# A change to a kernel

A Trainium2 kernel in raw Bass for eight cores. Each change is traced through the code before it is run; then its result is given, and at the end why.

## The inputs

From the reference program:

~~~python
D_MODEL = 2048
BATCH = 4
SEQ = 4096
DEPTH = 1
N_ATTN_HEADS = 8
HEAD_DIM = 128
ATTN_WIDTH = N_ATTN_HEADS * HEAD_DIM
POOL_WINDOWS = (2, 4, 8, 16)
N_POOL_GROUPS = len(POOL_WINDOWS)
POOL_GROUP_WIDTH = 256
POOL_WIDTH = N_POOL_GROUPS * POOL_GROUP_WIDTH
N_BRANCHES = 2
IN_WIDTH = 3 * ATTN_WIDTH + POOL_WIDTH + N_BRANCHES * D_MODEL
D_FF = 5632
CONV_WIDTH = 3
PLE_DIM = 256
Q_BLOCK = 128
EPS = 1e-6
kernel_name = "hybrid_stickbreak_pool_convffn_layer"
def setup_inputs(seed: int = 0) -> dict:
    key = jax.random.key(seed)
    ks = jax.random.split(key, 20)
    f32 = jnp.float32
    def w(k, shape, fan_in):
        return jax.random.normal(k, shape, f32) * (fan_in ** -0.5)
    def gain(k, shape):
        return 1.0 + 0.02 * jax.random.normal(k, shape, f32)
    return {
        "x": jax.random.normal(ks[0], (BATCH, SEQ, D_MODEL), f32),
        "p": jax.random.normal(ks[1], (DEPTH, BATCH, SEQ, PLE_DIM), f32),
        "norm_mix_pre": gain(ks[2], (DEPTH, D_MODEL)),
        "w_in": w(ks[3], (DEPTH, D_MODEL, IN_WIDTH), D_MODEL),
        "w_attn_branch": w(ks[4], (DEPTH, ATTN_WIDTH, D_MODEL), ATTN_WIDTH),
        "w_pool_group": w(ks[5], (DEPTH, N_POOL_GROUPS, POOL_GROUP_WIDTH, POOL_GROUP_WIDTH), POOL_GROUP_WIDTH),
        "pool_scale": gain(ks[6], (DEPTH, POOL_WIDTH)),
        "w_pool_branch": w(ks[7], (DEPTH, POOL_WIDTH, D_MODEL), POOL_WIDTH),
        "w_out": w(ks[8], (DEPTH, D_MODEL, D_MODEL), D_MODEL),
        "norm_mix_post": gain(ks[9], (DEPTH, D_MODEL)),
        "norm_ffn_pre": gain(ks[10], (DEPTH, D_MODEL)),
        "w_up": w(ks[11], (DEPTH, D_MODEL, 2 * D_FF), D_MODEL),
        "conv_w": w(ks[12], (DEPTH, CONV_WIDTH, 2 * D_FF), CONV_WIDTH),
        "conv_b": 0.01 * jax.random.normal(ks[13], (DEPTH, 2 * D_FF), f32),
        "w_down": w(ks[14], (DEPTH, D_FF, D_MODEL), D_FF),
        "norm_ffn_post": gain(ks[15], (DEPTH, D_MODEL)),
        "w_ple": w(ks[16], (DEPTH, PLE_DIM, D_MODEL), PLE_DIM),
        "w_ple_gate": w(ks[17], (DEPTH, D_MODEL, D_MODEL), D_MODEL),
        "norm_ple_post": gain(ks[18], (DEPTH, D_MODEL)),
    }
~~~

## The kernel

This version passes the check below. Parts that the changes do not touch are left out, as marked.

~~~python
import numpy as np
import contextlib
import concourse.bass as bass
import concourse.mybir as mybir
from concourse.bass_utils import run_bass_kernel_spmd
F32 = mybir.dt.float32
BF16 = mybir.dt.bfloat16
U8 = mybir.dt.uint8
AF = mybir.ActivationFunctionType
ALU = mybir.AluOpType
D = 2048
NH = 8
# ... lines 13 to 17 left out
SLOT = 4096
NSLOT = 4
NKV = 6
# ... lines 21 to 24 left out
KB = 1024
# ... lines 26 to 29 left out
WEIGHTS = {
# ... lines 31 to 41 left out
CHUNKS = {name: chunks_of(name) for name in WEIGHTS}
# ... lines 43 to 58 left out
    def mark(self, *key, by=1):
        self.n += by
        self.value[key] = self.n
        return by
    def at(self, *key):
        return self.value.get(key, 1) if self.h is None else self.value[key]
class Idle:
    def then_inc(self, h, n):
        return self
    def wait_ge(self, h, v):
        return None
# ... lines 70 to 77 left out
    def v(self, a=0, b=None):
        return self.ap[:, a:self.n if b is None else b]
def units_of(t):
    return [(h, c, b, 128 * b if c == 2 * t + 1 else 0)
            for h in range(NH) for c in range(2 * t + 1, -1, -1) for b in (3, 2, 1, 0)]
# ... lines 83 to 102 left out
    for key, w in keys:
# ... lines 104 to 118 left out
    for key, n in keys:
# ... lines 120 to 122 left out
def steps_in_kv():
# ... lines 124 to 126 left out
    late = [(("k", 7, h), 2) for h in range(5, 8)] + [(("v", 7, jj, cg), 2) for cg in range(2) for jj in range(4)]
# ... lines 128 to 131 left out
def build_program():
    nc = bass.Bass("TRN2", target_bir_lowering=False)
    dt_in = lambda name, shape: nc.dram_tensor(name, shape, F32, kind="ExternalInput").ap()
    internal = lambda name, shape, dt: nc.dram_tensor(name, shape, dt, kind="Internal").ap()
# ... lines 136 to 143 left out
    gains = dt_in("gains", [5, D])
# ... lines 145 to 152 left out
    scr = {name: internal("ws_" + name, [len(CHUNKS[name]), 128, SLOT], BF16) for name in WEIGHTS if name not in "kv"}
    for name in extra:
        scr[name] = internal("es_" + name, [128, extra[name]], BF16)
    scr["pT"] = internal("es_pT", [4, 128, 1024], BF16)
    with contextlib.ExitStack() as es:
        SBT = es.enter_context(nc.sbuf_tensor("SB", [128, SB_BYTES], U8))
        PS = es.enter_context(nc.psum_tensor("PS", [128, 8 * 512], F32))
# ... lines 160 to 167 left out
        gbc = alloc(D, F32)
# ... lines 169 to 182 left out
        def at(lo, nelem, dt):
            assert lo + nelem * (4 if dt == F32 else 2) <= SB_BYTES, lo
            return Buf(SBT, lo, nelem, dt)
# ... lines 186 to 197 left out
        r_y = base + 64 * KB
        r_a = r_y + 44 * KB
        xr = [at(r_xr, D, F32), at(r_xr + 8 * KB, D, F32), at(r_a + 28 * KB, D, F32)]
# ... lines 201 to 205 left out
        tcg = [at(r_y + i * 2 * KB, 512, F32) for i in range(6)]
        tcv = [at(r_y + (12 + i * 2) * KB, 512, F32) for i in range(6)]
        sga = [at(r_y + i * 2 * KB, 512, F32) for i in range(5)]
        sgb = [at(r_y + (10 + i * 2) * KB, 512, F32) for i in range(5)]
        tt = [at(r_y + (20 + i * 2) * KB, 512, F32) for i in range(5)]
        mh = at(r_y + 20 * KB, 7 * 512, BF16)
# ... lines 212 to 218 stand in the diff
        pgT = at(r_a + 16 * KB, 8 * 512, BF16)
        yh = at(r_a + 16 * KB, D, F32)
        wpg = at(r_a + 24 * KB, 2048, BF16)
        xns = [at(r_a + 24 * KB, D, BF16), at(r_a + 28 * KB, D, BF16)]
        pmat = at(r_a + 36 * KB, PM_N * 128, BF16)
        gbc2 = at(r_a + 36 * KB, D, F32)
        actT = at(r_a, NFC * 512, BF16)
        x2T = at(r_a, 16 * 512, BF16)
        wple = at(r_a + 16 * KB, 4096, BF16)
        pT = at(r_a + 24 * KB, 1024, BF16)
# ... lines 229 to 231 left out
        def sig(name):
            s = Sig(name)
            sigs.append(s)
            return s
        c_mats, c_cols, c_masks, mh_in = sig("mats_in"), sig("cols_in"), sig("masks_in"), sig("halo_masks_in")
        wk_in = [sig("wk_in%d" % i) for i in range(4)]
        wv_in = [sig("wv_in%d" % i) for i in range(4)]
        wq_in = [sig("wq_in%d" % i) for i in range(4)]
        ht_out, ht_in, hth_in = sig("ht_out"), sig("ht_in"), sig("hth_in")
        kept = [sig("kept%d" % i) for i in range(NSLOT)]
# ... lines 242 to 248 stand in the diff
        k_out, v_out = sig("k_out"), sig("v_out")
        pmat_in, wpg_in = sig("pmat_in"), sig("wpg_in")
        p_in, wple_in = sig("p_in"), sig("wple_in")
        x1_out = [sig("x1_out%d" % j) for j in range(4)]
        x2_out = [sig("x2_out%d" % j) for j in range(4)]
        y_out = [sig("y_out%d" % j) for j in range(4)]
        tr_pe, mm_pe, z_pe, cum_pe, av_pe = sig("tr_pe"), sig("mm_pe"), sig("z_pe"), sig("cum_pe"), sig("av_pe")
        sq_act, rstd_act, tr_act, ev_act = sig("sq_act"), sig("rstd_act"), sig("tr_act"), sig("ev_act")
        e_act, l_act, a_act, ln_act = sig("e_act"), sig("l_act"), sig("a_act"), sig("ln_act")
        tap_act, gelu_act, copy_act = sig("tap_act"), sig("gelu_act"), sig("copy_act")
        ms_dve, norm_dve, tr_dve, ev_dve = sig("ms_dve"), sig("norm_dve"), sig("tr_dve"), sig("ev_dve")
        sum_dve, o_dve, conv_dve, act_dve = sig("sum_dve"), sig("o_dve"), sig("conv_dve"), sig("act_dve")
        res_dve, red_dve, mul_dve, edge_dve = sig("res_dve"), sig("red_dve"), sig("mul_dve"), sig("edge_dve")
        def bank(b, lo=0, hi=512):
            return PS[:, b * 512 + lo:b * 512 + hi]
        def col(c, n=1):
            return small.v(c, c + n)
        def w3(buf, name, ci):
            nk, cw = CHUNKS[name][ci][1], WEIGHTS[name][5]
            return buf.v(0, nk * cw).rearrange("p (k c) -> p k c", c=cw)
        BANK, EMPTIED, IN_BANK, SLOT_AT, RING = {}, {}, {}, {}, []
        walk = {"first": True, "bank": 0}
        STEPS = {}
        for _t in range(3):
            STEPS.update(steps_before(_t))
        STEPS.update(steps_in_kv())
        def pe_bank(pe, key, emptier, *ekey):
            if walk["first"]:
                BANK[key] = walk["bank"] % NDENSE
                walk["bank"] += 1
                EMPTIED[key] = IN_BANK.get(BANK[key])
                IN_BANK[BANK[key]] = (emptier, ekey)
            if EMPTIED[key]:
                s, k = EMPTIED[key]
                pe.wait_ge(s.h, s.at(*k))
            return BANK[key]
        def pe_slot(pe, t, name, ci, *last):
            if walk["first"]:
                SLOT_AT[t, name, ci] = len(RING)
                RING.append((name, ci, last, t))
            r = SLOT_AT[t, name, ci]
            landed = (cast_in if is_cast(name, ci, t) else ring_in)[r % NSLOT]
            pe.wait_ge(landed.h, landed.at(r))
            return w3(ring[r % NSLOT], name, ci)
        def advance(bg, key, half=None):
# ... lines 294 to 595 left out
        def pe_o(pe, t):
            pe.wait_ge(ev_dve.h, ev_dve.at(*(("mixh", 3) if t == 0 else ("mix", t, 15))))
            for cg in range(4):
                last = ("oh", cg) if t == 0 else ("o", t, cg, 3)
                ws = [pe_slot(pe, t, "o", 2 * cg + i, *last) for i in range(2)]
                for j in range(4):
                    if j == 2 and t < 3:
                        pe_tr(pe, ("s1", t + 1), cg, xns[cg % 2], norm_dve, ("s1", t + 1), cg)
                    b = pe_bank(pe, ("o", t, cg, j), ev_dve, "o", t, cg, j)
                    pe_form_b(pe, b, mxT, 512, j, ws).then_inc(mm_pe.h, mm_pe.mark("o", t, cg, j))
                if t == 0:
                    b = pe_bank(pe, ("oh", cg), ev_dve, "oh", cg)
                    pe_form_b(pe, b, mxTh, 128, 0, ws).then_inc(mm_pe.h, mm_pe.mark("oh", cg))
        def pe_ffn(pe, t, bg):
            for j in range(4):
                advance(bg, ("first", t, j))
                pe_tr(pe, ("f", t), j, xny[j], norm_dve, ("f", t), j)
            if t == 0:
                pe_tr(pe, ("f", t), 4, xnh, norm_dve, ("f", t), 4)
# ... lines 615 to 632 left out
            for cg in range(4):
                for ksi in range(6):
                    ci = cg * 6 + ksi
                    ks, nk, _ = CHUNKS["d"][ci]
                    w = pe_slot(pe, t, "d", ci, "dk", t, cg, ksi, 3)
                    if cg == 0:
                        pe.wait_ge(act_dve.h, act_dve.at(t, ks + nk - 1))
                    for j in range(4):
                        advance(bg, ("dk", t, cg, ksi, j))
                        b = pe_bank(pe, ("d", t, cg, j), ev_dve, "d", t, cg, j) if ksi == 0 else BANK["d", t, cg, j]
                        for k in range(nk):
                            ins = pe.matmul(bank(b), actT.v((ks + k) * 512 + j * 128, (ks + k) * 512 + (j + 1) * 128), w[:, k, :],
                                            start=(ksi == 0 and k == 0), stop=(ksi == 5 and k == nk - 1), skip_group_check=True)
                        ins.then_inc(mm_pe.h, mm_pe.mark("dk", t, cg, ksi, j))
        def pe_ple(pe, t, bg):
            for j in range(4):
                advance(bg, ("fill", t, j))
# ... lines 650 to 655 left out
            for cg in range(4):
                ws = [pe_slot(pe, t, "pgate", 2 * cg + i, "pgate", t, cg, 3) for i in range(2)]
                for j0 in (0, 2):
                    for j in (j0, j0 + 1):
                        b = pe_bank(pe, ("pgate", t, cg, j), ev_act, "pgate", t, cg, j)
                        pe_form_b(pe, b, x2T, 512, j, ws).then_inc(mm_pe.h, mm_pe.mark("pgate", t, cg, j))
# ... lines 662 to 758 left out
        def act_s1_norm(act, t, j, xi, xnb, before):
            tag = ("s1", t)
            act.wait_ge(xr_in[xi].h, xr_in[xi].at(tag, j))
            for s, key in before:
                act.wait_ge(s.h, s.at(*key))
            act.activation(out=xnb.v(), in_=xr[xi].v(), func=AF.Square, accum_out=col(j)).then_inc(
                sq_act.h, sq_act.mark(tag, j))
            act_rstd(act, tag, j, 16 + j, 8 + j)
        def act_q(act, t, i):
# ... lines 768 to 772 left out
            act.activation(out=qo.v(i * 512, (i + 1) * 512), in_=bank(BANK["q", t, i]), func=AF.Copy, scale=QSCALE).then_inc(
                ev_act.h, ev_act.mark("q", t, i))
        def act_kv_load(act, t, g, h, c):
            G = GBASE[t] + g
            if G >= NKV:
                act.wait_ge(av_pe.h, av_pe.at(LAST_UNIT[G - NKV]))
            act.dma_start(out=kvr[G % NKV].v(), in_=KVs[h, c]).then_inc(kvr_in[G % NKV].h, kvr_in[G % NKV].mark(G, by=16))
        LAST_UNIT = {}
        for t_ in (0, "h", 1, 2, 3):
            if t_ == "h":
# ... lines 783 to 798 stand in the diff
                    act.wait_ge(cum_pe.h, cum_pe.at(U))
                    if U >= 3:
                        act.wait_ge(av_pe.h, av_pe.at(U - 3))
                    if i >= 3 and i % 4 == 2 and (i - 3) // 4 + NKV < len(groups):
                        act_kv_load(act, t, (i - 3) // 4 + NKV, *groups[(i - 3) // 4 + NKV])
# ... lines 804 to 819 left out
        def act_halo_attention(act):
            units = HALO_UNITS
            n = len(units)
            for s in range(n + 3):
                if s == 0:
                    act.wait_ge(k_out.h, k_out.at(6))
                    act.wait_ge(v_out.h, v_out.at(6))
# ... lines 827 to 843 left out
        def act_s3(act, t, bg):
# ... lines 845 to 880 left out
            for M in range(4):
                for name, sg, user in (("ga", sga, "ab"), ("gp", sgb, "mix")):
                    for i in range(4):
# ... lines 884 to 886 left out
                        if M:
                            act.wait_ge(ev_dve.h, ev_dve.at(user, t, m - 4))
                        elif t:
                            act.wait_ge(res_dve.h, res_dve.at("p", t - 1, 3))
                        act.activation(out=sg[i].v(), in_=bank(BANK[name, t, m]), func=AF.Sigmoid).then_inc(
                            ev_act.h, ev_act.mark(name, t, m))
                    if t == 0:
                        act.wait_ge(mm_pe.h, mm_pe.at(name + "h", M, 1))
                        if M:
                            act.wait_ge(ev_dve.h, ev_dve.at(user + "h", M - 1))
                        act.activation(out=sg[4].v(), in_=bank(BANK[name + "h", M]), func=AF.Sigmoid).then_inc(
                            ev_act.h, ev_act.mark(name + "h", M))
        def act_sumsq(act, src_sig, skey, piece, c, *mark):
            act.wait_ge(src_sig.h, src_sig.at(*skey))
            act.wait_ge(sq_act.h, sq_act.n)
            act.activation(out=gsq.v(), in_=piece, func=AF.Square, accum_out=col(c)).then_inc(sq_act.h, sq_act.mark(*mark))
        def act_o(act, t):
            tag = ("s1", t + 1)
            for cg in range(4):
                if t < 3:
# ... lines 907 to 910 left out
                    else:
                        before = [(norm_dve, (tag, cg - 2)), (tr_pe, (tag, cg - 2, 1))]
                    act_s1_norm(act, t + 1, cg, cg % 2, xns[cg % 2], before)
# ... lines 914 to 925 stand in the diff
                    act_q(act, t + 1, 2 * j + 1)
                act.wait_ge(res_dve.h, res_dve.at("o", t, j))
                act.activation(out=(xny[j] if j < 4 else xnh).v(), in_=xr[XSLOT[j]].v(), func=AF.Square,
                               accum_out=col(j)).then_inc(sq_act.h, sq_act.mark(("f", t), j))
                act_rstd(act, ("f", t), j, 16 + j, 8 + j)
        def act_ffn(act, t, bg):
            act.wait_ge(res_dve.h, res_dve.at("o", t, 3))
# ... lines 933 to 954 left out
                            gelu_act.h, gelu_act.mark(t, f))
            for cg in range(4):
                for ksi in range(6):
# ... lines 958 to 965 stand in the diff
                advance(bg, ("fill", t, j))
                act.wait_ge(res_dve.h, res_dve.at("d", t, j))
                act.activation(out=xny[j].v(), in_=xr[XSLOT[j]].v(), func=AF.Copy).then_inc(copy_act.h, copy_act.mark(t, j))
# ... lines 969 to 971 left out
            late = []
            for cg in range(4):
                for j0 in (0, 2):
                    for j in (j0, j0 + 1):
                        n = cg * 4 + j
                        act.wait_ge(mm_pe.h, mm_pe.at("pgate", t, cg, j))
                        if n >= 4:
                            act.wait_ge(mul_dve.h, mul_dve.at(t, (n - 4) // 4, j))
                        act.activation(out=sgp[j].v(), in_=bank(BANK["pgate", t, cg, j]), func=AF.Sigmoid).then_inc(
# ... lines 981 to 984 left out
                    late = [(cg, j0), (cg, j0 + 1)]
# ... lines 986 to 998 left out
        XSLOT = (0, 1, 2, 0, 1)
# ... lines 1000 to 1115 left out
        def dve_s3(dve, t, bg):
# ... lines 1117 to 1119 left out
            for cc in range(1, 8, 2):
                advance(bg, ("pl", t, cc - 1))
                dve.wait_ge(mm_pe.h, mm_pe.at("pl", t, cc))
                dve.tensor_copy(plT.v(cc * 512, (cc + 1) * 512), bank(BANK["pl", t, cc])).then_inc(
# ... lines 1124 to 1129 left out
            for M in range(4):
# ... lines 1131 to 1135 left out
                for i in range(4):
                    m = 4 * M + i
                    dve_gated(dve, "pb", "gp", (t, m), (t, m), (t, m), sgb[i], sgb[i], None)
                    dve.wait_ge(ev_dve.h, ev_dve.at("pb", t, m))
                    dve.tensor_tensor(out=mxT.v(m * 512, (m + 1) * 512), in0=sgb[i].v(), in1=tt[i].v(),
                                      op=ALU.add).then_inc(ev_dve.h, ev_dve.mark("mix", t, m))
                if t == 0:
                    dve_gated(dve, "pbh", "gph", (M,), (M,), (M,), sgb[4], sgb[4], None)
                    dve.wait_ge(ev_dve.h, ev_dve.at("pbh", M))
                    dve.tensor_tensor(out=mxTh.v(M * 512, (M + 1) * 512), in0=sgb[4].v(), in1=tt[4].v(),
                                      op=ALU.add).then_inc(ev_dve.h, ev_dve.mark("mixh", M))
        def dve_gated(dve, name, gate, k1, k2, k3, dst, sg, before):
            dve.wait_ge(mm_pe.h, mm_pe.at(name, *k1))
            dve.wait_ge(ev_act.h, ev_act.at(gate, *k2))
            if before:
                dve.wait_ge(ev_dve.h, ev_dve.at(*before))
            dve.tensor_tensor(out=dst.v(), in0=bank(BANK[(name,) + k1]), in1=sg.v(), op=ALU.mult).then_inc(
                ev_dve.h, ev_dve.mark(name, *k3))
        def dve_o(dve, t):
            for cg in range(4):
                if t < 3:
                    dve_s1_norm(dve, t + 1, cg, cg % 2)
# ... lines 1158 to 1178 stand in the diff
                    dve_ms(dve, ("f", t), i, i, 16 + i, 1, sq_act, ("f", t), i)
                    if i == 0:
                        dve.wait_ge(gain2_in.h, gain2_in.at(t))
                    dve_norm(dve, ("f", t), i, xr[XSLOT[i]].v(), 8 + i, xny[i] if i < 4 else xnh, gbc2)
        def dve_sum_res(dve, tag, nb, *last):
            dve.wait_ge(sq_act.h, sq_act.at(*last))
            dve.tensor_reduce(out=col(34, nb), in_=col(40, nb * 4).rearrange("p (j c) -> p j c", c=4),
                              axis=mybir.AxisListType.X, op=ALU.add).then_inc(red_dve.h, red_dve.mark(tag))
            dve_ms(dve, tag, 0, 34, 22, nb, red_dve, tag)
# ... lines 1188 to 1199 stand in the diff
                advance(bg, ("first", t, j))
                dve_tr(dve, ("f", t), j, h2T, 512, j)
            if t == 0:
                dve_tr(dve, ("f", t), 4, h2Th, 128, 0)
            corr4 = corr.v().rearrange("p (s c e) -> p s c e", s=4, e=2)
            wtap = lambda ch, tap: cf.v(CF_CONVW + ch * 3 + tap, CF_CONVW + ch * 3 + tap + 1)
            for Fg in range(22):
                for part in range(2):
                    if t == 0:
# ... lines 1209 to 1211 left out
                        for ml in range(2):
                            ch = part * NFC + 2 * Fg + ml
                            e = bank(BANK["uph", Fg, part], ml * 128, (ml + 1) * 128).rearrange("p (s r) -> p s r", r=32)
                            dve.tensor_scalar(out=corr4[:, :, ch, 1], in0=e[:, :, 31], scalar1=wtap(ch, 0), scalar2=None,
                                              op0=ALU.mult).then_inc(edge_dve.h, edge_dve.mark(Fg, part, ml, 0))
                            if Fg + part + ml:
                                dve.wait_ge(edge_dve.h, edge_dve.n - 1)
                            dve.tensor_scalar(out=tiny.v(0, 4), in0=e[:, :, 30], scalar1=wtap(ch, 0), scalar2=None,
                                              op0=ALU.mult).then_inc(edge_dve.h, edge_dve.mark(Fg, part, ml, 1))
                            dve.wait_ge(edge_dve.h, edge_dve.at(Fg, part, ml, 1))
                            dve.scalar_tensor_tensor(out=corr4[:, :, ch, 0], in0=e[:, :, 31], scalar=wtap(ch, 1),
                                                     in1=tiny.v(0, 4), op0=ALU.mult, op1=ALU.add).then_inc(
                                edge_dve.h, edge_dve.mark(*((Fg, part) if ml else (Fg, part, ml, 2))))
                    for f in (2 * Fg, 2 * Fg + 1):
# ... lines 1226 to 1230 left out
                        dve.scalar_tensor_tensor(out=tcb.v(1, 512), in0=bank(ps, 0, 511), scalar=wtap(ch, 1), in1=tcb.v(1, 512),
                                                 op0=ALU.mult, op1=ALU.add).then_inc(conv_dve.h, conv_dve.mark(t, part, f, 0))
                        dve.wait_ge(conv_dve.h, conv_dve.at(t, part, f, 0))
                        dve.scalar_tensor_tensor(out=tcb.v(2, 512), in0=bank(ps, 0, 510), scalar=wtap(ch, 0), in1=tcb.v(2, 512),
                                                 op0=ALU.mult, op1=ALU.add).then_inc(conv_dve.h, conv_dve.mark(t, part, f))
                        if t == 0:
                            dve.wait_ge(edge_dve.h, edge_dve.at(Fg, part))
                        dve.tensor_tensor(out=tcb.v(0, 2), in0=tcb.v(0, 2), in1=corr4[:, t, ch, :], op=ALU.add).then_inc(
                            edge_dve.h, edge_dve.mark(t, part, f))
                if Fg % 2:
                    for f in range(2 * Fg - 2, 2 * Fg + 2):
# ... lines 1242 to 1246 left out
                        dve.tensor_tensor(out=actT.v(f * 512, (f + 1) * 512), in0=tcg[f % 6].v(), in1=tcv[f % 6].v(),
                                          op=ALU.mult).then_inc(act_dve.h, act_dve.mark(t, f))
            for cg in range(4):
                for ksi in range(6):
# ... lines 1251 to 1262 stand in the diff
                if j:
                    dve_tr(dve, ("p", t), j - 1, x2T, 512, j - 1)
            dve_tr(dve, ("p", t), 3, x2T, 512, 3)
            for cg in range(4):
                for j in range(4):
                    dve.wait_ge(mm_pe.h, mm_pe.at("e", t, cg, j))
                    dve.wait_ge(ev_act.h, ev_act.at("pgate", t, cg, j))
                    dve.tensor_tensor(out=y.v(j * D + cg * 512, j * D + (cg + 1) * 512), in0=bank(BANK["e", t, cg, j]),
                                      in1=sgp[j].v(), op=ALU.mult).then_inc(mul_dve.h, mul_dve.mark(t, cg, j))
# ... lines 1272 to 1278 stand in the diff
            for t in range(4):
                dve_s3(dve, t, bg)
                dve_o(dve, t)
                bg = dve_attention(dve, t + 1) if t < 3 else iter(())
                dve_ffn(dve, t, bg)
                dve_ple(dve, t, bg)
        def conversions():
# ... lines 1286 to 1293 stand in the diff
            eng.wait_ge(conv_out[i % NCONV].h, conv_out[i % NCONV].at(i))
        def pool_cast(pool, o, i_, n, s, *key):
            for c0 in range(0, n, 1024):
                c1 = min(n, c0 + 1024)
                pool.dma_start(out=o[:, c0:c1], in_=i_[:, c0:c1]).then_inc(
                    s.h, s.mark(*(key if c1 == n else key + (c0,)), by=16))
# ... lines 1300 to 1303 left out
        def pool_convert(pool, name, ci):
            i = ORDER[name, ci]
            s = conv_out[i % NCONV]
            if i >= 2:
                s2 = conv_out[(i - 2) % NCONV]
                pool.wait_ge(s2.h, s2.at(i - 2))
            if name in WEIGHTS:
                pool_cast(pool, scr[name][ci], src[name][ci], CHUNKS[name][ci][1] * WEIGHTS[name][5], s, i)
            elif ci is not None:
                pool_cast(pool, scr[name][ci], src[name][ci], 1024, s, i)
            else:
                pool_cast(pool, scr[name], src[name], extra[name], s, i)
        def pool_program(pool):
            pool.dma_start(out=cm.v(0, CM_MASK), in_=cmat[:, 0:CM_MASK]).then_inc(c_mats.h, c_mats.mark(by=16))
# ... lines 1318 to 1323 left out
            for c in range(4):
                pool_cast(pool, wq[c].v(), src["q"][c], SLOT, wq_in[c], c)
            pool.wait_ge(mm_pe.h, mm_pe.at("qh", 3))
# ... lines 1327 to 1338 stand in the diff
                    n = CHUNKS[name][ci][1] * WEIGHTS[name][5]
# ... lines 1340 to 1345 stand in the diff
                return
            name, ci, last, t = RING[r - NSLOT]
            eng.wait_ge(mm_pe.h, mm_pe.at(*last))
            if is_kept(name, ci, t):
                eng.wait_ge(kept[r % NSLOT].h, kept[r % NSLOT].at(r - NSLOT))
        ring_at = [0]
        def sp_ring(sp, t, name, ci):
            upto = min(len(RING), SLOT_AT[t, name, ci] + NSLOT)
            while ring_at[0] < upto:
# ... lines 1355 to 1358 left out
                if not is_cast(nm, cj, rt):
# ... lines 1360 to 1365 left out
                    sp.dma_start(out=ring[r % NSLOT].v(0, n), in_=scr[nm][cj][:, 0:n]).then_inc(
# ... lines 1367 to 1369 left out
        def sp_keep(sp, r):
# ... lines 1371 to 1373 left out
            sp.dma_start(out=scr[nm][cj][:, 0:n], in_=ring[r % NSLOT].v(0, n)).then_inc(
                kept[r % NSLOT].h, kept[r % NSLOT].mark(r, by=16))
        def sp_x(sp, i, rows, tag, j, *before):
            for s, key in before:
                sp.wait_ge(s.h, s.at(*key))
            sp.dma_start(out=xr[i].v(), in_=rows).then_inc(xr_in[i].h, xr_in[i].mark(tag, j, by=16))
        def sp_gain(sp, gi, *tag):
            sp.dma_start(out=gbc.v(), in_=gains[gi].partition_broadcast(128)).then_inc(gain_in.h, gain_in.mark(*tag, by=16))
# ... lines 1382 to 1391 left out
        def sp_k_out(sp, c):
            sp.wait_ge(ev_act.h, ev_act.at("k", c, 6))
            sp.wait_ge(ev_dve.h, ev_dve.at("k", c, 7))
            sp.dma_start(out=KVs[:, c, :, 0:512].rearrange("h p x -> p h x"),
                         in_=kst.v().rearrange("p (h x) -> p h x", x=512)).then_inc(k_out.h, k_out.mark(c, by=16))
        def sp_kv(sp):
# ... lines 1398 to 1400 left out
            for c in range(8):
                for n in range(7 + 7 * c, 14 + 4 * c) if c < 2 else range(15 + 4 * c, min(37, 19 + 4 * c)):
                    sp_block(sp, n)
                if c == 7:
                    converted(sp, "mhalo", None)
                    sp.wait_ge(mm_pe.h, mm_pe.at("v", 6, 3, 1))
                    sp.dma_start(out=mh.v(), in_=scr["mhalo"]).then_inc(mh_in.h, mh_in.mark(by=16))
                sp_k_out(sp, c)
                if c == 1:
# ... lines 1410 to 1412 left out
                    sp.dma_start(out=HT0, in_=hT2[0].v()).then_inc(ht_out.h, ht_out.mark("tile", by=16))
                    sp.dma_start(out=HTH, in_=hTh0.v()).then_inc(ht_out.h, ht_out.mark(by=16))
                if c == 7:
# ... lines 1416 to 1418 left out
                    sp.dma_start(out=hT.v(), in_=HT0).then_inc(ht_in.h, ht_in.mark(by=16))
                sp.wait_ge(ev_act.h, ev_act.at("v", c, 2, 1))
                sp.wait_ge(ev_dve.h, ev_dve.at("v", c, 3, 1))
                sp.dma_start(out=KVs[:, c, :, 512:1024].rearrange("h p x -> p h x"),
                             in_=vst.v().rearrange("p (h x) -> p h x", x=512)).then_inc(v_out.h, v_out.mark(c, by=16))
                if c == 1:
                    for n in range(19, 23):
                        sp_block(sp, n)
                    sp.wait_ge(mm_pe.h, mm_pe.at("qh", 3))
                    sp.dma_start(out=cf.v(), in_=colf).then_inc(c_cols.h, c_cols.mark(by=16))
# ... lines 1429 to 1434 stand in the diff
                converted(sp, "pmat", None)
# ... lines 1436 to 1450 stand in the diff
                    sp_gain(sp, 0, "s1", t + 1)
# ... lines 1452 to 1458 stand in the diff
                    sp_x(sp, j % 2, xown[own(t + 1, j), :], ("s1", t + 1), j, (norm_dve, (("s1", t + 1), j - 2)))
            sp_ring(sp, t, "o", 7)
            if t < 3:
# ... lines 1462 to 1468 stand in the diff
                before = [] if t < 3 else [(y_out[3 if j == 0 else 1], (t - 1,))]
                sp_x(sp, j, xown[own(t, j), :], ("s3", t), j, *before)
            if t < 3:
# ... lines 1472 to 1474 left out
        def sp_ffn(sp, t):
            if t < 3:
                sp_ring(sp, t + 1, "q", 3)
            for j in range(4):
                sp.wait_ge(res_dve.h, res_dve.at("o", t, j))
                sp.dma_start(out=X1[own(t, j), :], in_=xr[XSLOT[j]].v()).then_inc(x1_out[j].h, x1_out[j].mark(t, by=16))
                if j == 0:
                    sp_x(sp, 0, xown[own(t, 3), :], ("s3", t), 3, (x1_out[0], (t,)), (norm_dve, (("f", t), 0)))
# ... lines 1483 to 1490 stand in the diff
            sp.wait_ge(mm_pe.h, mm_pe.at("dk", t, 3, 5, 3))
            sp_x(sp, 2, X1[own(t, 2), :], ("d", t), 2, (x1_out[2], (t,)))
            if t == 0:
                converted(sp, "wple", None)
            sp.dma_start(out=wple.v(), in_=scr["wple"]).then_inc(wple_in.h, wple_in.mark(t, by=16))
# ... lines 1496 to 1498 left out
            sp.dma_start(out=pT.v(), in_=scr["pT"][t]).then_inc(p_in.h, p_in.mark(t, by=16))
            for j in range(4):
                sp.wait_ge(res_dve.h, res_dve.at("d", t, j))
                sp.dma_start(out=X2[own(t, j), :], in_=xr[XSLOT[j]].v()).then_inc(x2_out[j].h, x2_out[j].mark(t, by=16))
# ... lines 1503 to 1514 left out
        def sp_program(sp):
# ... lines 1516 to 1521 left out
            for j in range(4):
                sp.wait_ge(res_dve.h, res_dve.at("p", 3, j))
                sp.dma_start(out=out[own(3, j), :], in_=xr[XSLOT[j]].v()).then_inc(y_out[j].h, y_out[j].mark(3, by=16))
# ... lines 1525 to 1541 left out
def _constants(half):
# ... lines 1543 to 1560 left out
    for c in range(7):
        for b in range(4):
            key = 512 * c + 128 * b + i
# ... lines 1564 to 1581 left out
def kernel(x, p, norm_mix_pre, w_in, w_attn_branch, w_pool_group, pool_scale, w_pool_branch, w_out,
# ... lines 1583 to 1586 left out
    gains = np.stack([f(norm_mix_pre)[0], f(norm_mix_post)[0], f(norm_ffn_pre)[0], f(norm_ffn_post)[0],
# ... lines 1588 to 1622 left out
~~~

## The check

Each version is built for the chip and then run in the instruction-level simulator with its race detector on. The run must end, and the outputs must be finite and agree with the reference within bounds. A version can fail by a data race, a semaphore race, a deadlock, NaN or inf, wrong values, a read of memory that it has not written, or a refusal by the build. The simulator fills memory that was never written with NaN and refuses most reads of bytes that still belong to an earlier tile.

## Change 1, to the kernel above

~~~diff
--- before.py
+++ after.py
@@ -212,7 +212,8 @@
         hTh = at(r_y + 30 * KB, 16 * 128, BF16)
         plTh = at(r_y + 34 * KB, 8 * 128, BF16)
         pgTh = at(r_y + 36 * KB, 8 * 128, BF16)
-        mxTh = at(r_y + 38 * KB, 16 * 128, BF16)
+        mxTh = at(r_y + 40 * KB, 16 * 128, BF16)
+        gbc3 = at(r_y + 32 * KB, D, F32)
         ub = at(r_a, 4 * 1024, BF16)
         plT = at(r_a + 8 * KB, 8 * 512, BF16)
         mxT = at(r_a, 16 * 512, BF16)
@@ -242,7 +243,7 @@
         conv_out = [sig("converted%d" % i) for i in range(NCONV)]
         xkv_in = [sig("xkv_in%d" % i) for i in range(3)]
         xr_in = [sig("xr_in%d" % i) for i in range(3)]
-        gain_in, gain2_in = sig("gain_in"), sig("gain2_in")
+        gain_in, gain2_in, gain3_in = sig("gain_in"), sig("gain2_in"), sig("gain3_in")
         ring_in = [sig("ring_in%d" % i) for i in range(NSLOT)]
         cast_in = [sig("cast_in%d" % i) for i in range(NSLOT)]
         kvr_in = [sig("kvr_in%d" % i) for i in range(NKV)]
@@ -783,16 +784,18 @@
                 LAST_UNIT.update({GBASE["h"] + i: UBASE["h"] + i for i in range(len(HALO_UNITS))})
             else:
                 LAST_UNIT.update({GBASE[t_] + g: UBASE[t_] + 4 * g + 3 for g in range(len(units_of(t_)) // 4)})
+        def act_kv_first(act, t):
+            act.wait_ge(k_out.h, k_out.at(7 if t else 1))
+            act.wait_ge(v_out.h, v_out.at(7 if t else 1))
+            for g in range(NKV):
+                act_kv_load(act, t, g, *units_of(t)[4 * g][0:2])
         def act_attention(act, t):
             units = units_of(t)
             n = len(units)
             groups = [units[i][0:2] for i in range(0, n, 4)]
             for s in range(n + 4):
-                if s == 0:
-                    act.wait_ge(k_out.h, k_out.at(7 if t else 1))
-                    act.wait_ge(v_out.h, v_out.at(7 if t else 1))
-                    for g in range(NKV):
-                        act_kv_load(act, t, g, *groups[g])
+                if s == 0 and t == 0:
+                    act_kv_first(act, 0)
                 i = s - 2
                 if 0 <= i < n:
                     lo, U = units[i][3], UBASE[t] + i
@@ -914,12 +917,13 @@
                 for j in range(4):
                     if j == 2 and t < 3:
                         act_tr(act, tag, cg, hT, 512, cg)
-                    act_sumsq(act, ev_dve, ("o", t, cg, j), y.v(j * D + cg * 512, j * D + (cg + 1) * 512), 40 + j * 4 + cg,
-                              "yo", t, cg, j)
+                    act_sumsq(act, mm_pe, ("o", t, cg, j), bank(BANK["o", t, cg, j]), 40 + j * 4 + cg, "yo", t, cg, j)
                 if t == 0:
-                    act_sumsq(act, ev_dve, ("oh", cg), yh.v(cg * 512, (cg + 1) * 512), 56 + cg, "yoh", cg)
+                    act_sumsq(act, mm_pe, ("oh", cg), bank(BANK["oh", cg]), 56 + cg, "yoh", cg)
             nb = 5 if t == 0 else 4
             act_rstd(act, ("ro", t), 0, 22, 28, nb)
+            if t < 3:
+                act_kv_first(act, t + 1)
             for j in range(nb):
                 if t < 3 and j < 4:
                     act_q(act, t + 1, 2 * j)
@@ -958,8 +962,7 @@
                     for j in range(4):
                         advance(bg, ("dk", t, cg, ksi, j))
                 for j in range(4):
-                    act_sumsq(act, ev_dve, ("d", t, cg, j), y.v(j * D + cg * 512, j * D + (cg + 1) * 512), 40 + j * 4 + cg,
-                              "yd", t, cg, j)
+                    act_sumsq(act, mm_pe, ("dk", t, cg, 5, j), bank(BANK["d", t, cg, j]), 40 + j * 4 + cg, "yd", t, cg, j)
         def act_ple(act, t, bg):
             act_rstd(act, ("rd", t), 0, 22, 28, 4)
             for j in range(4):
@@ -1158,21 +1161,23 @@
                 for j in range(4):
                     if j == 2 and t < 3:
                         dve_tr(dve, ("s1", t + 1), cg, hT, 512, cg)
-                    dve.wait_ge(mm_pe.h, mm_pe.at("o", t, cg, j))
-                    dve.tensor_copy(y.v(j * D + cg * 512, j * D + (cg + 1) * 512), bank(BANK["o", t, cg, j])).then_inc(
+                    dve.wait_ge(sq_act.h, sq_act.at("yo", t, cg, j))
+                    if cg + j == 0:
+                        dve.wait_ge(gain3_in.h, gain3_in.at(t))
+                    dve.tensor_tensor(out=y.v(j * D + cg * 512, j * D + (cg + 1) * 512), in0=bank(BANK["o", t, cg, j]),
+                                      in1=gbc3.v(cg * 512, (cg + 1) * 512), op=ALU.mult).then_inc(
                         ev_dve.h, ev_dve.mark("o", t, cg, j))
                 if t == 0:
-                    dve.wait_ge(mm_pe.h, mm_pe.at("oh", cg))
+                    dve.wait_ge(sq_act.h, sq_act.at("yoh", cg))
                     if cg == 0:
                         dve.wait_ge(mm_pe.h, mm_pe.at("pb", 0, 15))
-                    dve.tensor_copy(yh.v(cg * 512, (cg + 1) * 512), bank(BANK["oh", cg])).then_inc(
+                    dve.tensor_tensor(out=yh.v(cg * 512, (cg + 1) * 512), in0=bank(BANK["oh", cg]),
+                                      in1=gbc3.v(cg * 512, (cg + 1) * 512), op=ALU.mult).then_inc(
                         ev_dve.h, ev_dve.mark("oh", cg))
             nb = 5 if t == 0 else 4
             dve_sum_res(dve, ("ro", t), nb, *(("yoh", 3) if t == 0 else ("yo", t, 3, 3)))
             for j in range(nb + 1):
                 if j < nb:
-                    if j == 0:
-                        dve.wait_ge(gain_in.h, gain_in.at("ro", t))
                     dve_res(dve, "o", t, j, y.v(j * D, (j + 1) * D) if j < 4 else yh.v(), ("s3", t))
                 if j:
                     i = j - 1
@@ -1188,12 +1193,18 @@
             dve.wait_ge(rstd_act.h, rstd_act.at(tag, 0))
         def dve_res(dve, name, t, j, yv, xtag):
             xs = XSLOT[j]
+            dve.wait_ge(xr_in[xs].h, xr_in[xs].at(xtag, j))
+            dve.wait_ge(ev_dve.h, ev_dve.n)
+            dve.scalar_tensor_tensor(out=xr[xs].v(), in0=yv, scalar=col(28 + j), in1=xr[xs].v(), op0=ALU.mult,
+                                     op1=ALU.add).then_inc(res_dve.h, res_dve.mark(name, t, j))
+        def dve_res_ple(dve, t, j, yv, xtag):
+            xs = XSLOT[j]
             dve.scalar_tensor_tensor(out=yv, in0=yv, scalar=col(28 + j), in1=gbc.v(), op0=ALU.mult,
-                                     op1=ALU.mult).then_inc(norm_dve.h, norm_dve.mark("y", name, t, j))
+                                     op1=ALU.mult).then_inc(norm_dve.h, norm_dve.mark("y", "p", t, j))
             dve.wait_ge(xr_in[xs].h, xr_in[xs].at(xtag, j))
-            dve.wait_ge(norm_dve.h, norm_dve.at("y", name, t, j))
+            dve.wait_ge(norm_dve.h, norm_dve.at("y", "p", t, j))
             dve.tensor_tensor(out=xr[xs].v(), in0=yv, in1=xr[xs].v(), op=ALU.add).then_inc(
-                res_dve.h, res_dve.mark(name, t, j))
+                res_dve.h, res_dve.mark("p", t, j))
         def dve_ffn(dve, t, bg):
             dve.wait_ge(res_dve.h, res_dve.at("o", t, 3))
             for j in range(4):
@@ -1251,12 +1262,14 @@
                     for j in range(4):
                         advance(bg, ("dk", t, cg, ksi, j))
                 for j in range(4):
-                    dve.wait_ge(mm_pe.h, mm_pe.at("dk", t, cg, 5, j))
-                    dve.tensor_copy(y.v(j * D + cg * 512, j * D + (cg + 1) * 512), bank(BANK["d", t, cg, j])).then_inc(
+                    dve.wait_ge(sq_act.h, sq_act.at("yd", t, cg, j))
+                    if cg + j == 0:
+                        dve.wait_ge(gain_in.h, gain_in.at("rd", t))
+                    dve.tensor_tensor(out=y.v(j * D + cg * 512, j * D + (cg + 1) * 512), in0=bank(BANK["d", t, cg, j]),
+                                      in1=gbc.v(cg * 512, (cg + 1) * 512), op=ALU.mult).then_inc(
                         ev_dve.h, ev_dve.mark("d", t, cg, j))
         def dve_ple(dve, t, bg):
             dve_sum_res(dve, ("rd", t), 4, "yd", t, 3, 3)
-            dve.wait_ge(gain_in.h, gain_in.at("rd", t))
             for j in range(4):
                 dve_res(dve, "d", t, j, y.v(j * D, (j + 1) * D), ("d", t))
                 advance(bg, ("fill", t, j))
@@ -1272,7 +1285,7 @@
             dve_sum_res(dve, ("rp", t), 4, "yp", t, 3, 3)
             dve.wait_ge(gain_in.h, gain_in.at("rp", t))
             for j in range(4):
-                dve_res(dve, "p", t, j, y.v(j * D, (j + 1) * D), ("p", t))
+                dve_res_ple(dve, t, j, y.v(j * D, (j + 1) * D), ("p", t))
         def dve_program(dve):
             bg = dve_first_attentions(dve)
             dve_kv(dve, bg)
@@ -1286,8 +1299,8 @@
             order = [("mhalo", None)] + [("u", c) for c in range(4)] + [("pmat", None), ("wpg", None)]
             for M in range(4):
                 order += [("ga", 2 * M), ("gp", 2 * M), ("ab", M), ("pb", M)]
-            return order + [("o", c) for c in range(8)] + [("wple", None)] + [("pT", i) for i in range(4)]
-        LATE = [("pgate", c) for c in range(8)]
+            return order + [("wple", None)] + [("pT", i) for i in range(4)]
+        LATE = [("o", c) for c in range(8)] + [("pgate", c) for c in range(8)]
         ORDER = {key: i for i, key in enumerate(conversions() + LATE)}
         def converted(eng, name, ci):
             i = ORDER[name, ci]
@@ -1327,12 +1340,10 @@
             pool.dma_start(out=cm.v(CM_MASK, CM_N), in_=cmat[:, CM_MASK:CM_N]).then_inc(c_masks.h, c_masks.mark(by=16))
             todo = conversions()
             for i, (name, ci) in enumerate(todo):
-                c, g = divmod(32 + 80 * i // len(todo), 16)
+                c, g = divmod(24 + 88 * i // len(todo), 16)
                 pool.wait_ge(mm_pe.h, mm_pe.at(*(("k", c, g) if g < 8 else ("v", c, g % 4, (g - 8) // 4))))
                 pool_convert(pool, name, ci)
-            for i, (name, ci) in enumerate(LATE):
-                pool.wait_ge(mm_pe.h, mm_pe.at("u", 0, i // 4, i % 4))
-                pool_convert(pool, name, ci)
+            late = list(LATE)
             for r, (name, ci, _, t) in enumerate(RING):
                 if is_cast(name, ci, t):
                     ring_free(pool, r)
@@ -1340,6 +1351,9 @@
                     for c0 in range(0, n, 1024):
                         pool.dma_start(out=ring[r % NSLOT].v(c0, c0 + 1024), in_=src[name][ci][:, c0:c0 + 1024]).then_inc(
                             cast_in[r % NSLOT].h, cast_in[r % NSLOT].mark(*((r,) if c0 + 1024 == n else (r, c0)), by=16))
+                    for key in late[0:2]:
+                        pool_convert(pool, *key)
+                    del late[0:2]
         def ring_free(eng, r):
             if r < NSLOT:
                 eng.wait_ge(mm_pe.h, mm_pe.at("k", 7, 7))
@@ -1429,6 +1443,11 @@
             sp.dma_start(out=hTh.v(), in_=HTH).then_inc(hth_in.h, hth_in.mark(by=16))
         def own(t, j):
             return slice(t * 512 + j * 128, t * 512 + (j + 1) * 128)
+        def sp_pool_mats(sp, t):
+            sp.dma_start(out=pmat.v(), in_=scr["pmat"]).then_inc(pmat_in.h, pmat_in.mark(t, by=16))
+            sp.dma_start(out=wpg.v(), in_=scr["wpg"]).then_inc(wpg_in.h, wpg_in.mark(t, by=16))
+        def sp_gain3(sp, t):
+            sp.dma_start(out=gbc3.v(), in_=gains[1].partition_broadcast(128)).then_inc(gain3_in.h, gain3_in.mark(t, by=16))
         def sp_s3(sp, t):
             sp_ring(sp, t, "u", 0)
             if t == 0:
@@ -1436,15 +1455,16 @@
                 converted(sp, "wpg", None)
                 sp.wait_ge(k_out.h, k_out.at(7))
                 sp.wait_ge(v_out.h, v_out.at(7))
+                sp_pool_mats(sp, t)
             else:
+                sp.wait_ge(mul_dve.h, mul_dve.at(t - 1, 3, 3))
+                sp_pool_mats(sp, t)
                 for j in range(4):
                     r0 = own(t - 1, j)
                     sp.wait_ge(res_dve.h, res_dve.at("p", t - 1, j))
                     sp.dma_start(out=out[r0, :], in_=xr[XSLOT[j]].v()).then_inc(y_out[j].h, y_out[j].mark(t - 1, by=16))
                     if j == 0:
                         sp_x(sp, 0, X2[own(t - 1, 3), :], ("p", t - 1), 3, (y_out[0], (t - 1,)), (x2_out[3], (t - 1,)))
-            sp.dma_start(out=pmat.v(), in_=scr["pmat"]).then_inc(pmat_in.h, pmat_in.mark(t, by=16))
-            sp.dma_start(out=wpg.v(), in_=scr["wpg"]).then_inc(wpg_in.h, wpg_in.mark(t, by=16))
             if t < 3:
                 if t:
                     sp.wait_ge(norm_dve.h, norm_dve.at("y", "p", t - 1, 3))
@@ -1452,7 +1472,12 @@
                 for j in range(2):
                     before = [(y_out[3], (t - 1,)), (y_out[1], (t - 1,))] if t else [(mm_pe, ("v", 7, 3, 1))]
                     sp_x(sp, j, xown[own(t + 1, j), :], ("s1", t + 1), j, *before)
+            if t:
+                sp_gain3(sp, t)
             sp_ring(sp, t, "o", 0)
+            if t == 0:
+                sp.wait_ge(mm_pe.h, mm_pe.at("pbh", 3))
+                sp_gain3(sp, t)
             if t < 3:
                 for j in range(2, 4):
                     sp_ring(sp, t, "o", 2 * j - 2)
@@ -1462,7 +1487,7 @@
                 sp.wait_ge(norm_dve.h, norm_dve.at(("s1", t + 1), 3))
             else:
                 sp.wait_ge(norm_dve.h, norm_dve.at("y", "p", t - 1, 3))
-            sp_gain(sp, 1, "ro", t)
+            sp_gain(sp, 3, "rd", t)
             sp.wait_ge(mm_pe.h, mm_pe.at(*(("plh", 1) if t == 0 else ("pl", t, 7))))
             sp.dma_start(out=gbc2.v(), in_=gains[2].partition_broadcast(128)).then_inc(gain2_in.h, gain2_in.mark(t, by=16))
             for j in range(2):
@@ -1483,8 +1508,6 @@
                 if j == 1 and t == 0:
                     sp_x(sp, 1, xhalo, ("s3", t), 4, (x1_out[1], (t,)), (norm_dve, (("f", t), 1)))
             sp_ring(sp, t, "d", 15 if t < 2 else 19)
-            sp.wait_ge(norm_dve.h, norm_dve.at(("f", t), 4 if t == 0 else 3))
-            sp_gain(sp, 3, "rd", t)
             sp_x(sp, 0, X1[own(t, 0), :], ("d", t), 0, (x1_out[3], (t,)), (x1_out[0], (t,)))
             sp_x(sp, 1, X1[own(t, 1), :], ("d", t), 1, (x1_out[1], (t,)))
             sp_ring(sp, t, "d", 23)
~~~

### Trace

1. The diff, in order.
- `mxTh` moves to `r_y+40K`. New `gbc3` takes `r_y+32K`, 8 KiB.
- New semaphore `gain3_in`.
- `act_kv_first` holds the first NKV K/V loads. For t>0 it is called from `act_o`.
- The o and d square sums read PSUM on ACT instead of `y` and `yh`.
- DVE evacuates o, oh and d after `sq_act`, multiplied by `gbc3` or `gbc`.
- `dve_res` becomes one instruction; `dve_res_ple` keeps the old pair.
- `("o", c)` moves from `conversions()` to `LATE`. Each cast ring load is followed by two late conversions, as long as `late` holds any.
- `pmat` and `wpg` load earlier for t>0; `gbc` skips "ro" and takes "rd" early.

2. Space. `gbc3` is 2048·4 = 8192 bytes, `r_y+32K` to `r_y+40K`. `mxTh` is 16·128·2 = 4096 bytes, ending at `r_y+44K`, which is `r_a`. The two do not overlap. `gbc3` covers half of `hTh` (30–34K), all of `plTh` (34–36K) and all of `pgTh` (36–38K). The total does not grow. The definition of `y` is left out; it needs 32 KiB.

3. Does the t=0 load of `gbc3` overwrite halo operands? SP waits for `mm_pe.at("pbh", 3)` before `sp_gain3`. The Trainium skill (TensorE page) states that matmuls start and complete in program order. That wait therefore covers earlier PE reads of `plTh`, `pgTh` and `hTh`; the producers of the first two precede those reads. DVE reads `gbc3` only after `gain3_in.at(0)`. The wait stands at cg=0, j=0, ahead of all 16 o pieces and of the oh pieces on the same queue.

4. For t=1..3 `sp_gain3` follows `mul_dve.at(t-1, 3, 3)` on SP. That DVE instruction comes after all o evacuations of t-1, whose completion `dve_res` also awaited through `ev_dve.n`. At t=3 the `("y","p")` wait inside `if t < 3` is skipped, but the `mul_dve` wait remains. `sga`, `sgb` and `tt` end at 30K, below `gbc3`. Each `gain3_in` increment of 16 is consumed before the next one is issued.

5. Can ACT and DVE collide in a PSUM bank? For ("o",0,0,0), PE increments `mm_pe`, ACT squares the bank and increments `sq_act`, and DVE waits for `sq_act.at("yo",0,0,0)`. The next PE user waits for the `ev_dve` mark, which follows both readers. The last d piece ("dk",t,3,5,3) has the same chain, and oh likewise. Both engines may read fp32 PSUM, and the DVE multiply has only one PSUM tensor input. No conflict remains.

6. Does the added DVE-after-ACT edge form a cycle? In d, ACT and DVE both advance through (cg, 5, 3) before the piece loop, and PE advances each (cg, ksi, j) before the matmuls of that j. In o, `act_s1_norm` for cg precedes the pieces on ACT and `dve_s1_norm` precedes them on DVE. At j=2 all three handle the transpose. SP issues gain3 before its waits for s1 rows 2 and 3. No cycle appears there.

7. The fused residual. `in0=yv` was written by DVE four times per row. `dve.wait_ge(ev_dve.h, ev_dve.n)` covers all of them, including the last. `col(28+j)` is ordered by `rstd_act` at the end of `dve_sum_res`, and `xr` by `xr_in`. Multiplying by gain first and by rstd later gives the same product; the square sum uses the ungained bank. Two SBUF tensors and one pointer scalar are legal, all from partition 0.

8. `gbc` now holds "rd" after `norm_dve.at(("s1",t+1),3)`, or at t=3 after `("y","p",2,3)`. Its old readers, s1 and then ple, are finished. The f norm uses `gbc2`. DVE waits for `gain_in.at("rd", t)` at the first d piece. The next load, "rp", is in left-out lines.

9. `act_kv_first(act, t+1)` waits for `k_out` and `v_out` at 7, and each load waits for `av_pe.at(LAST_UNIT[G-NKV])`. Those units belong to the preceding attention, finished before `act_o(t)`. `units_of(t)[4*g][0:2]` equals `groups[g]`, and the first NKV loads are still ahead of later ones on ACT. For t=0 the call remains at s==0.

10. `pmat` (from `r_a+36K`) and `wpg` (`r_a+24K` to 28K) load after `mul_dve.at(t-1,3,3)`. The e matmuls that read `pT` at `r_a+24K` feed that multiply. `xr[2]` is at 28–36K, between them. Among the former users, `actT` and `gbc2` were done by the end of ffn. `gsq` is used while `actT` fills `r_a`, so it cannot lie there. This move closes.

11. Does moving o into `LATE` deadlock at t=0? Pool converts o only after a cast ring load, and `ring_free` for ring entry r waits for the matmul that last read r-4. If o at t=0 is read from `scr` and the first cast comes after o 7, Pool waits for an o matmul, PE for the slot, SP for `converted`, and all stop. If o at t=0 is itself a cast entry, it comes from `src["o"]` in fp32, and the late conversions are needed only at t=1. `is_cast` and the guard inside `sp_ring` are left out.

12. What do the printed lines say about that? `is_kept` is distinct from `is_cast`, so some cast chunks may not be written back. That would fit names in `LATE`, which have their own conversion. Sixteen late entries at two per cast need eight casts. The printed lines do not establish a wait cycle.

13. The conversion gate is now `divmod(24 + 88*i//len(todo), 16)`. For i=0 it is c=1, g=8, a v matmul. The largest value is below 112, so c stays at 6. Every key exists, and `ORDER` still runs in Pool's issue order: `conversions()` first, then `LATE`.

14. Weighing. Buffers, PSUM handoffs and gains close. The riskiest new access is the `gbc3` load over the halo operands, closed by `mm_pe.at("pbh", 3)`. The remaining danger is the o conversion order, a deadlock only under one reading of an unprinted predicate. The forecast is a pass, with moderate confidence.

Verdict before the run: it passes the check (chance of passing: 62 in 100).

### Result

The version passed the check.

## Why change 1 passed

A near version failed with a data race:

~~~text
PsumBankConflict: PSUM bank conflict (core 0): DVE READ(PS) and the earlier Activation READ(PS) both use PSUM bank 0, partitions 0-31, and nothing orders them: the earlier instruction is Activation instruction #732 and engine DVE is only synchronized with Activation instructions through #731.
Prior Instruction I-31727 : ACT Activation out=[dt.bfloat16@SB_set+14848:[[106240, 128], [1, 512]], dt.float32@SB_set+40:[[53120, 128], [1, 1]]] in=[dt.float32@PS_set:[[4096, 128], [1, 512]], 0, 1, 0] func=ActivationFunctionType.Square  update:S[sq_act]++1
[cut]
~~~

From that version to this one (the hunks that bear on the fault; 3 others are left out):

~~~diff
--- before.py
+++ after.py
@@ -1162,5 +1162,5 @@
                     if j == 2 and t < 3:
                         dve_tr(dve, ("s1", t + 1), cg, hT, 512, cg)
-                    dve.wait_ge(mm_pe.h, mm_pe.at("o", t, cg, j))
+                    dve.wait_ge(sq_act.h, sq_act.at("yo", t, cg, j))
                     if cg + j == 0:
                         dve.wait_ge(gain3_in.h, gain3_in.at(t))
@@ -1169,5 +1169,5 @@
                         ev_dve.h, ev_dve.mark("o", t, cg, j))
                 if t == 0:
-                    dve.wait_ge(mm_pe.h, mm_pe.at("oh", cg))
+                    dve.wait_ge(sq_act.h, sq_act.at("yoh", cg))
                     if cg == 0:
                         dve.wait_ge(mm_pe.h, mm_pe.at("pb", 0, 15))
@@ -1263,5 +1263,5 @@
                         advance(bg, ("dk", t, cg, ksi, j))
                 for j in range(4):
-                    dve.wait_ge(mm_pe.h, mm_pe.at("dk", t, cg, 5, j))
+                    dve.wait_ge(sq_act.h, sq_act.at("yd", t, cg, j))
                     if cg + j == 0:
                         dve.wait_ge(gain_in.h, gain_in.at("rd", t))
~~~

The place most exposed is PSUM. After the change ACT squares each o, oh and d result straight from its bank, while DVE reads the same bank to multiply by the gain. The rule, from the Trainium skill's PSUM page, is that two engines must not access one bank and quadrant at once, reads against reads included. The line that keeps them apart is `dve.wait_ge(sq_act.h, sq_act.at("yo", t, cg, j))`, with its "yoh" and "yd" counterparts. ACT's own wait on `mm_pe` puts the matmul first, so the order is PE, ACT, DVE. The next user of the bank waits for the `ev_dve` mark alone, and that now covers both readers.

The near version had DVE wait on `mm_pe` instead. That put each read after the matmul but left the two reads unordered. Its message says so: DVE READ and the earlier Activation READ on bank 0, partitions 0-31, with DVE synchronized only through Activation instruction #731 while the reader is #732, a Square that increments `sq_act`. Its accumulator output is fp32 element 40 of the row, and the square sums use `col(40 + j * 4 + cg)` for o and d and `col(56 + cg)` for oh. So it is an o or d piece with cg=0 and j=0, not oh; the message does not say which of the two.

On a chip. No chip run of this version is shown, and a pass in the simulator leaves that open.

The trace in hindsight. The forecast was right, and step 5 decided it: PE, then `sq_act`, then DVE, with `ev_dve` covering both readers.

Step 11's deadlock, left open in step 12, does not occur in the passing version; `is_cast` and the guard in `sp_ring` are left out, so how o reaches the ring at t=0 remains unseen. Step 12's write-back idea is a guess. Step 8 left the "rp" load open on unprinted lines; the pass shows the check found no fault there. Step 2 left the extent of `y` unseen, and step 10 places `gsq` by inference.

To carry over. When a second engine starts reading a PSUM bank directly, check that the two readers are ordered with each other by a semaphore, besides each being ordered after the matmul and before the bank's next use.
